# Reordering of deferred work in memory attention, the gate-projection block products, and the shared Strassen-style unit routine

A Trainium2 kernel in Tile, reviewed for correctness before it was run.

## The reference

~~~python
import jax, jax.numpy as jnp
from jax import lax
import numpy as np
D_MODEL = 1024
BATCH = 1
SEQ = 1024
DEPTH = 1
MEM_LEN = 256
CHUNK = 128
SG_GROUPS = 8
SG_GROUP_DIM = 64
SG_WIDTH = SG_GROUPS * SG_GROUP_DIM
MLA_HEADS = 8
MLA_NOPE = 64
MLA_ROPE = 32
MLA_V = 64
MLA_QK = MLA_NOPE + MLA_ROPE
MLA_Q_RANK = 384
MLA_KV_RANK = 256
MLA_WIDTH = MLA_HEADS * MLA_V
MEM_HEADS = 4
MEM_HEAD_DIM = 128
MEM_WIDTH = MEM_HEADS * MEM_HEAD_DIM
N_BRANCH = 3
D_FF = 2816
ROPE_BASE = 10000.0
EPS = 1e-6
Q_BLOCK = 128
NEG = -1e30
COL_U = 0
COL_V = COL_U + SG_WIDTH
COL_CQ = COL_V + SG_WIDTH
COL_CKV = COL_CQ + MLA_Q_RANK
COL_KR = COL_CKV + MLA_KV_RANK
COL_QM = COL_KR + MLA_ROPE
COL_GATE = COL_QM + MEM_WIDTH
IN_COLS = COL_GATE + N_BRANCH * D_MODEL
kernel_name = "hybrid_gated_sgu_mla_memxattn_macaron"
def rmsnorm(x, g):
    xf = x.astype(jnp.float32)
    y = xf * lax.rsqrt(jnp.mean(xf * xf, axis=-1, keepdims=True) + EPS)
    return (y * g.astype(jnp.float32)).astype(x.dtype)
def layernorm(x, g, b):
    xf = x.astype(jnp.float32)
    mu = jnp.mean(xf, axis=-1, keepdims=True)
    xc = xf - mu
    y = xc * lax.rsqrt(jnp.mean(xc * xc, axis=-1, keepdims=True) + EPS)
    return (y * g.astype(jnp.float32) + b.astype(jnp.float32)).astype(x.dtype)
def rope(x, positions):
    half = x.shape[-1] // 2
    inv = ROPE_BASE ** (-jnp.arange(half, dtype=jnp.float32) / half)
    ang = positions.astype(jnp.float32)[:, :, None] * inv
    cos = jnp.cos(ang)[:, :, None, :]
    sin = jnp.sin(ang)[:, :, None, :]
    x1 = x[..., :half].astype(jnp.float32)
    x2 = x[..., half:].astype(jnp.float32)
    return jnp.concatenate([x1 * cos - x2 * sin, x2 * cos + x1 * sin], axis=-1).astype(x.dtype)
def swiglu(x, w_gu, w_down):
    g, u = jnp.split(x @ w_gu, 2, axis=-1)
    return (jax.nn.silu(g) * u) @ w_down
def spatial_gating(u, v, ln_g, ln_b, w_s, b_s):
    B, S, _ = v.shape
    nc = S // CHUNK
    v = layernorm(v, ln_g, ln_b).reshape(B, nc, CHUNK, SG_GROUPS, SG_GROUP_DIM)
    causal = jnp.tril(jnp.ones((CHUNK, CHUNK), dtype=bool))
    w = jnp.where(causal[None], w_s, jnp.zeros_like(w_s))
    mixed = jnp.einsum('gts,bcsgd->bctgd', w, v) + b_s.T[None, None, :, :, None]
    return u * mixed.reshape(B, S, SG_WIDTH)
def causal_block_attention(q, k, v):
    B, S, H, Dqk = q.shape
    Dv = v.shape[-1]
    nb = S // Q_BLOCK
    scale = Dqk ** -0.5
    qb = q.reshape(B, nb, Q_BLOCK, H, Dqk).transpose(1, 0, 2, 3, 4)
    kpos = jnp.arange(S)
    def one_block(args):
        i, qi = args
        s = jnp.einsum('bqhd,bkhd->bhqk', qi, k).astype(jnp.float32) * scale
        qpos = i * Q_BLOCK + jnp.arange(Q_BLOCK)
        mask = kpos[None, :] <= qpos[:, None]
        s = jnp.where(mask[None, None], s, NEG)
        p = jax.nn.softmax(s, axis=-1)
        return jnp.einsum('bhqk,bkhd->bqhd', p.astype(v.dtype), v)
    out = lax.map(one_block, (jnp.arange(nb), qb))
    return out.transpose(1, 0, 2, 3, 4).reshape(B, S, H * Dv)
def mla(c_q, c_kv, k_rope, positions, cq_norm, w_uq, ckv_norm, w_ukv, q_norm, k_norm):
    B, S, _ = c_q.shape
    q = (rmsnorm(c_q, cq_norm) @ w_uq).reshape(B, S, MLA_HEADS, MLA_QK)
    q = rmsnorm(q, q_norm)
    q = jnp.concatenate([q[..., :MLA_NOPE], rope(q[..., MLA_NOPE:], positions)], axis=-1)
    kv = (rmsnorm(c_kv, ckv_norm) @ w_ukv).reshape(B, S, MLA_HEADS, MLA_NOPE + MLA_V)
    k_nope, v = kv[..., :MLA_NOPE], kv[..., MLA_NOPE:]
    k_pe = jnp.broadcast_to(k_rope[:, :, None, :], (B, S, MLA_HEADS, MLA_ROPE))
    k = rmsnorm(jnp.concatenate([k_nope, k_pe], axis=-1), k_norm)
    k = jnp.concatenate([k[..., :MLA_NOPE], rope(k[..., MLA_NOPE:], positions)], axis=-1)
    return causal_block_attention(q, k, v)
def memory_attention(q_m, mem, mem_norm, w_kv, q_norm, k_norm):
    B, S, _ = q_m.shape
    q = rmsnorm(q_m.reshape(B, S, MEM_HEADS, MEM_HEAD_DIM), q_norm)
    kv = rmsnorm(mem, mem_norm) @ w_kv
    M = mem.shape[1]
    k = rmsnorm(kv[..., :MEM_WIDTH].reshape(B, M, MEM_HEADS, MEM_HEAD_DIM), k_norm)
    v = kv[..., MEM_WIDTH:].reshape(B, M, MEM_HEADS, MEM_HEAD_DIM)
    s = jnp.einsum('bshd,bmhd->bhsm', q, k).astype(jnp.float32) * (MEM_HEAD_DIM ** -0.5)
    p = jax.nn.softmax(s, axis=-1)
    return jnp.einsum('bhsm,bmhd->bshd', p.astype(v.dtype), v).reshape(B, S, MEM_WIDTH)
def setup_inputs(seed: int = 0) -> dict:
    key = jax.random.key(seed)
    ks = iter(jax.random.split(key, 40))
    def nrm(shape, scale):
        return jax.random.normal(next(ks), shape, jnp.float32) * scale
    def gain(n):
        return 1.0 + nrm((DEPTH, n), 0.05)
    L = DEPTH
    d = D_MODEL
    x = nrm((BATCH, SEQ, d), 1.0)
    mem = nrm((BATCH, MEM_LEN, d), 1.0)
    offset = jax.random.randint(next(ks), (BATCH, 1), 0, 1024, dtype=jnp.int32)
    positions = offset + jnp.arange(SEQ, dtype=jnp.int32)[None, :]
    return {
        "x": x,
        "mem": mem,
        "positions": positions,
        "ffn1_norm": gain(d),
        "ffn1_w_gu": nrm((L, d, 2 * D_FF), d ** -0.5),
        "ffn1_w_down": nrm((L, D_FF, d), D_FF ** -0.5),
        "mix_norm": gain(d),
        "w_in": nrm((L, d, IN_COLS), d ** -0.5),
        "b_gate": nrm((L, N_BRANCH * d), 0.02),
        "sg_ln_g": gain(SG_WIDTH),
        "sg_ln_b": nrm((L, SG_WIDTH), 0.02),
        "sg_w": nrm((L, SG_GROUPS, CHUNK, CHUNK), 0.5 * CHUNK ** -0.5),
        "sg_b": 1.0 + nrm((L, SG_GROUPS, CHUNK), 0.1),
        "mla_cq_norm": gain(MLA_Q_RANK),
        "mla_w_uq": nrm((L, MLA_Q_RANK, MLA_HEADS * MLA_QK), MLA_Q_RANK ** -0.5),
        "mla_ckv_norm": gain(MLA_KV_RANK),
        "mla_w_ukv": nrm((L, MLA_KV_RANK, MLA_HEADS * (MLA_NOPE + MLA_V)), MLA_KV_RANK ** -0.5),
        "mla_q_norm": gain(MLA_QK),
        "mla_k_norm": gain(MLA_QK),
        "mem_norm": gain(d),
        "mem_w_kv": nrm((L, d, 2 * MEM_WIDTH), d ** -0.5),
        "mem_q_norm": gain(MEM_HEAD_DIM),
        "mem_k_norm": gain(MEM_HEAD_DIM),
        "w_branch_a": nrm((L, SG_WIDTH, d), SG_WIDTH ** -0.5),
        "w_branch_b": nrm((L, MLA_WIDTH, d), MLA_WIDTH ** -0.5),
        "w_branch_c": nrm((L, MEM_WIDTH, d), MEM_WIDTH ** -0.5),
        "w_out": nrm((L, d, d), d ** -0.5),
        "ffn2_norm": gain(d),
        "ffn2_w_gu": nrm((L, d, 2 * D_FF), d ** -0.5),
        "ffn2_w_down": nrm((L, D_FF, d), D_FF ** -0.5),
    }
def reference(x, mem, positions, ffn1_norm, ffn1_w_gu, ffn1_w_down, mix_norm, w_in, b_gate,
              sg_ln_g, sg_ln_b, sg_w, sg_b, mla_cq_norm, mla_w_uq, mla_ckv_norm, mla_w_ukv,
              mla_q_norm, mla_k_norm, mem_norm, mem_w_kv, mem_q_norm, mem_k_norm,
              w_branch_a, w_branch_b, w_branch_c, w_out, ffn2_norm, ffn2_w_gu, ffn2_w_down):
    B, S, _ = x.shape
    for l in range(DEPTH):
        x = x + 0.5 * swiglu(rmsnorm(x, ffn1_norm[l]), ffn1_w_gu[l], ffn1_w_down[l])
        h = rmsnorm(x, mix_norm[l])
        z = h @ w_in[l]
        u = jax.nn.gelu(z[..., COL_U:COL_V], approximate=False)
        v = jax.nn.gelu(z[..., COL_V:COL_CQ], approximate=False)
        y_a = spatial_gating(u, v, sg_ln_g[l], sg_ln_b[l], sg_w[l], sg_b[l])
        y_b = mla(z[..., COL_CQ:COL_CKV], z[..., COL_CKV:COL_KR], z[..., COL_KR:COL_QM], positions,
                  mla_cq_norm[l], mla_w_uq[l], mla_ckv_norm[l], mla_w_ukv[l],
                  mla_q_norm[l], mla_k_norm[l])
        y_c = memory_attention(z[..., COL_QM:COL_GATE], mem, mem_norm[l], mem_w_kv[l],
                               mem_q_norm[l], mem_k_norm[l])
        gates = jax.nn.sigmoid(z[..., COL_GATE:] + b_gate[l]).reshape(B, S, N_BRANCH, D_MODEL)
        merged = (gates[:, :, 0] * (y_a @ w_branch_a[l])
                  + gates[:, :, 1] * (y_b @ w_branch_b[l])
                  + gates[:, :, 2] * (y_c @ w_branch_c[l]))
        x = x + merged @ w_out[l]
        x = x + 0.5 * swiglu(rmsnorm(x, ffn2_norm[l]), ffn2_w_gu[l], ffn2_w_down[l])
    return x
_drawn_inputs = setup_inputs
def setup_inputs(seed=0):
    import zlib
    import numpy as np
    out = dict(_drawn_inputs(seed))
    spreads = {}
    factors = {'ffn1_norm': 2.752,
     'b_gate': 8.0,
     'sg_ln_g': 53.845,
     'sg_ln_b': 200.0,
     'mla_cq_norm': 8.0,
     'mla_ckv_norm': 8.0,
     'mla_q_norm': 8.0,
     'mla_k_norm': 8.0,
     'mem_norm': 8.0,
     'mem_q_norm': 8.0,
     'mem_k_norm': 8.0,
     'ffn2_norm': 3.354,
     'sg_b': 8.0}
    for name, (base, spread) in spreads.items():
        noise = np.random.default_rng([zlib.crc32(name.encode()), seed]).standard_normal(out[name].shape)
        drawn = base * np.exp(spread * noise) if base else spread * noise
        out[name] = __import__('jax').numpy.asarray(drawn.astype(out[name].dtype))
    for name, factor in factors.items():
        out[name] = (out[name] * factor).astype(out[name].dtype)
    return out
~~~

## The kernel before

This version passed the check below.

Parts that the change does not touch are left out, as marked.

~~~python
from contextlib import ExitStack, nullcontext
import concourse.bass as bass
import concourse.tile as tile
from concourse import mybir
from concourse._compat import with_exitstack
from concourse.masks import make_identity
F32 = mybir.dt.float32
F32R = mybir.dt.float32r
BF16 = mybir.dt.bfloat16
I32 = mybir.dt.int32
ACT = mybir.ActivationFunctionType
ALU = mybir.AluOpType
AXX = mybir.AxisListType.X
P = 128
D = 1024
S = 1024
DT = D // P
NT = S // P
F = 2816
FT = F // P
SGW = 512
SGG = 8
H = 8
NOPE = 64
ROPE = 32
QK = NOPE + ROPE
VD = 64
QR = 384
KVR = 256
MH = 4
MD = 128
ML = 256
EPS = 1e-6
NEG = -1e30
MAGIC = 1.5 * 2.0**23
ZQ = 3 * DT
ZU = ZQ + MH
ZC = ZU + SGW // P
ZB = ZC + 2
LW = KVR + ROPE + P
RW = (LW + SGW) // 2
RSQRT = 1573622528.0
class Kernel:
    def __init__(self, ctx, tc, a, out):
        self.tc, self.nc, self.a, self.out, self.last, self.hold, self.queue = tc, tc.nc, a, out, None, None, None
        pool = lambda name, bufs=1, **k: ctx.enter_context(tc.tile_pool(name=name, bufs=bufs, **k))
# ... lines 47 to 54 left out
    def h4(self, dt=F32):
        return self.hp.tile([P, 2, 512], dt, name="h4", tag="h", bufs=16)
# ... lines 57 to 59 left out
    def x4(self, dt=F32):
        return self.xp.tile([P, 2, 512], dt, name="x4", tag="x", bufs=10)
    def split_pair(self, room=None):
        return tuple((room or self.x4)(F32R).rearrange("p a w -> p (a w)") for _ in range(2))
    def raw(self):
        return self.wp.tile([P, D], F32, name="raw", tag="raw", bufs=3)
    def wide(self, tag):
        return self.wp.tile([P, D], F32R, name=tag, tag=tag, bufs=5)
    def row(self):
        return self.tp.tile([P, 512], F32, name="t", tag="t", bufs=6)
    def fetch(self, src, rooms=()):
        n, width = src.shape[1:]
        per, rooms = D // width, list(rooms)
# ... lines 73 to 92 left out
    def mm(self):
        return self.pm.tile([P, 2, 512], F32, name="mm", tag="mm", bufs=2)
    def single(self):
        return self.pm.tile([P, 512], F32, name="one", tag="one", bufs=4)
    def banks(self, name):
        return self.tc.tile_pool(name=name, bufs=1, space=bass.MemoryType.PSUM)
    def bank(self):
        return self.ps.tile([P, 512], F32, name="bank", tag="b", bufs=4)
# ... lines 101 to 119 left out
    def rsqrt_steps(self, v, n):
        nc = self.nc
        t = lambda dt, nm: self.small.tile([P, n], dt, name=nm, tag=nm)
# ... lines 123 to 137 left out
    def rms_steps(self, ss, n, width):
        v = self.small.tile([P, n], F32, name="rms_v", tag="rms_v")
# ... lines 140 to 152 left out
    def stat(self, nm, n):
        return self.small.tile([P, n], F32, name=nm, tag=nm)
    def bcast_row(self, pool, name, src, n, **k):
        t = pool.tile([P, n], F32, name=name, **k)
        self.nc.sync.dma_start(t, src.partition_broadcast(P))
        return t
    def constants(self):
        nc, const = self.nc, self.const
        self.ident = const.tile([P, P], F32, name="ident")
        make_identity(nc, self.ident)
        self.ones = const.tile([P, 1], F32, name="ones")
        nc.gpsimd.memset(self.ones, 1.0)
        warm = const.tile([P, 1], F32, name="warm")
# ... lines 166 to 170 left out
    def causal_mask(self, const):
        nc = self.nc
        ncols = NT * P
        self.mask = const.tile([P, ncols], F32, name="mask")
# ... lines 175 to 179 left out
    def late_constants(self):
        nc, a, const = self.nc, self.a, self.const
        def load(name, shape):
            t = const.tile(shape, F32, name="c_" + name)
# ... lines 184 to 191 left out
        self.gq_m = const.tile([P, 1], F32, name="gq_m")
        nc.gpsimd.tensor_scalar(self.gq_m, self.mq_g, -MD ** -0.5, None, op0=ALU.mult)
        self.pick = const.tile([P, 2], F32, name="pick")
# ... lines 195 to 199 left out
        for n in ("q", "k"):
            g = const.tile([QK, 1], F32, name=f"g_ev_{n}")
# ... lines 202 to 204 left out
            rope_g[n] = const.tile([P, ROPE], F32, name=f"rope_g_{n}")
            nc.sync.dma_start(rope_g[n], a[f"mla_{n}_norm"][NOPE:].partition_broadcast(P))
        pos = const.tile([P, NT], I32, name="pos_i")
        nc.sync.dma_start(pos, a["positions"])
        inv = const.tile([P, ROPE // 2], F32, name="inv")
# ... lines 210 to 212 left out
    def rope_tables(self, rope_g, pos_i, inv):
# ... lines 214 to 216 left out
        self.rope = {q: [const.tile([P, NT, half], F32, name=f"rope_{q}{i}") for i in range(4)] for q in ("q", "k")}
# ... lines 218 to 221 left out
        pos = const.tile([P, NT], F32, name="pos")
# ... lines 223 to 329 left out
    def after(self, i, first):
        self.tc.add_manual_dep(
# ... lines 332 to 348 left out
    def qkv(self, lat, asides, p1):
# ... lines 350 to 354 left out
        T = 2
        with tc.tile_pool(name="qkvp", bufs=1) as p:
            for i0 in range(0, NT, 2):
                k = p.tile([P, T, H, QK], F32, name="k", bufs=2)
                q = (p1 if i0 % 4 else p).tile([P, T, H, QK], F32, name="q")
# ... lines 360 to 457 left out
    def layer_norm(self, v, mark):
        nc = self.nc
        st = self.small.tile([P, 2, 6], F32, name="bn", tag="bn")
        mv = self.small.tile([P, 2, 2], F32, name="mv", tag="mv")
# ... lines 462 to 470 left out
    def sgu(self, rows, p, sink, aside):
        nc, a, tc = self.nc, self.a, self.tc
        v8 = lambda tag, hf, dt=F32R: (p if hf else self.pv).tile([P, 4, SGW], dt, name=tag)
# ... lines 474 to 541 left out
    def squares(self, srcs):
# ... lines 543 to 551 left out
        yield ts[0]
    def rounded(self, src, dst, scaled=None):
        nc = self.nc
        hi, lo = self.wide("whi"), self.wide("wlo")
# ... lines 556 to 559 left out
        yield
        if scaled:
            scaled(x)
        self.split(hi, lo, x)
        for d, t in zip(dst, (hi, lo)):
# ... lines 565 to 572 left out
    def weight_jobs(self):
        self.wkv = self.dram.tile([2, 4, 2, P, D], F32, name="wkv")
        jobs = [self.rounded(self.a["mem_w_kv"][g][:, 2 * c:2 * c + 2], self.wkv[g, c])
                for g in range(2) for c in range(4)]
        self.wqs = self.dram.tile([3, 2, P, H * QK], F32, name="wqs")
        self.wks = self.dram.tile([2, 2, P, D], F32, name="wks")
        self.wss = self.dram.tile([2, P, D], F32, name="wss")
# ... lines 580 to 595 left out
    def row_jobs(self):
        self.mrows = self.dram.tile([2, 2, P, D], F32, name="mrows")
        def scaled(n):
            def f(x):
                scale = self.norm_scale(self.m_r)
# ... lines 601 to 605 left out
            return f
        return [self.rounded(self.a["mem"][:, 4 * n:4 * n + 4], self.mrows[n], scaled(n)) for n in range(2)]
    def mem_squares(self):
        return self.squares([[(slice(0, P), self.a["mem"][:, 4 * n:4 * n + 4])] for n in range(2)])
    def mem_root(self, t):
# ... lines 611 to 613 left out
        self.m_r = self.const.tile([P, ML // P], F32, name="m_r")
# ... lines 615 to 618 left out
    def query_roots(self, pair, t):
# ... lines 620 to 623 left out
        if pair == 0:
            self.mq_r, self.mq_nr = (
                self.const.tile([P, NT * MH], F32, name=n).rearrange("p (t h) -> p t h", h=MH) for n in ("mq_r", "mq_nr"))
# ... lines 627 to 631 left out
    def latent_sums(self, t):
        self.cq_s = self.const.tile([P, NT], F32, name="cq_s")
        self.nc.vector.tensor_copy(self.cq_s, self.token_sums(t))
    def mem_rows(self):
        views = lambda ts: [t[:, i].rearrange("p (c m) -> p c m", m=ML)[:, c]
                            for t in ts for i in range(2) for c in range(2)]
        ts = [[self.h4(F32R) for _ in range(2)] for _ in range(2)]
        for t, src in zip(ts, self.mrows):
            for x, y in zip(t, src):
                self.nc.sync.dma_start(x.bitcast(F32).rearrange("p a w -> p (a w)"), y)
        return [views([t[i] for t in ts]) for i in range(2)]
    def mem_kv(self, mt, w):
# ... lines 644 to 651 left out
        ps = product(w + self.mem_weights(0, [None], 3))
        x = self.h4().rearrange("p a (h d) -> p a h d", h=MH)
        self.head_norm(x, [ps[:, 0], ps[:, 1]])
        kt, vv = (tuple(self.h4(F32R) for _ in range(2)) for _ in range(2))
        kt = tuple(t.rearrange("p a (b m) -> p (a b) m", b=2) for t in kt)
        w = self.mem_weights(1, [None] * 4)
# ... lines 658 to 664 left out
        yield
        self.split(vv[0], vv[1], ps)
        yield kt, vv
    def mem_weights(self, g, rooms, c0=0):
        out = []
        for c, room in enumerate(rooms):
            ts = room() if room else (self.wide("whi"), self.wide("wlo"))
            for t, src in zip(ts, self.wkv[g, c0 + c]):
                i = self.nc.sync.dma_start(t.bitcast(F32), src)
                if not room:
                    self.after(i, self.vd_mark)
            out += [tuple(t[:, i * 512:i * 512 + 512] for t in ts) for i in range(2)]
        return out
    def mem_queries(self, qs, half, first):
        c = slice(half * 512, half * 512 + 512)
        for ts, src in zip(qs, self.mq):
            for t, x in zip(ts, src):
                self.after(self.nc.sync.dma_start(t[:, c].bitcast(F32), x[:, c]), first)
    def mem_attention(self, qt, rooms, kt, vv, filler, after, aside):
        nc = self.nc
        r, nr = self.mq_r, self.mq_nr
        st = {}
        def scores(i, k):
            t = 2 * i + k
            sc = self.mm().rearrange("p a (b m) -> p (a b) m", b=2)
            for hh in range(MH):
                last = self.last
                first = self.mm3(
                    sc[:, hh], tuple(x[:, t * P:(t + 1) * P] for x in qt[hh]), tuple(x[:, hh] for x in kt),
                    True, True)
                if i == hh == 0:
                    self.after(first, last)
            mx = self.stat("m_mx", MH)
            nc.vector.tensor_reduce(mx, sc, axis=AXX, op=ALU.min)
            nc.vector.tensor_tensor(mx, mx, r[:, t], op=ALU.mult)
            pr = rooms[t % len(rooms)]
            sm = self.stat("m_sm", MH)
            for hh in range(MH):
                nc.scalar.activation(
                    pr[:, hh], sc[:, hh], ACT.Exp, bias=mx[:, hh:hh + 1], scale=nr[:, t, hh:hh + 1],
                    accum_out=sm[:, hh:hh + 1])
            rs = self.stat("m_rs", MH)
            nc.vector.reciprocal(rs, sm)
            nc.gpsimd.tensor_tensor(pr, pr, rs.unsqueeze(2).to_broadcast([P, MH, ML]), op=ALU.mult)
            st[i, k] = pr
        def turn(i, k):
            if k == 0:
                st[i] = [tuple(self.wide(n).rearrange("p (h q) -> p h q", h=MH) for n in ("whi", "wlo")) for _ in range(2)]
            pr = st.pop((i, k))
            for m in range(2):
                self.to_feature4(
                    tuple(t[:, :, k * P:(k + 1) * P] for t in st[i][m]),
                    [pr[:, hh, m * P:(m + 1) * P] for hh in range(MH)])
        def value(i):
            pt = st.pop(i)
            for pair in range(MH // 2):
                o = self.bank().rearrange("p (b q) -> p b q", b=2)
                for hh in (2 * pair, 2 * pair + 1):
                    for m in range(2):
                        s = tuple(t[:, m, hh * MD:(hh + 1) * MD] for t in vv)
                        self.mm3(o[:, hh % 2], s, tuple(t[:, hh] for t in pt[m]), m == 0, m == 1)
                for hh in (2 * pair, 2 * pair + 1):
                    self.split(*(t[:, 2 * i * P:2 * (i + 1) * P] for t in yt[hh]), o[:, hh % 2])
        S, T, V = scores, turn, value
        R = lambda: aside(behind=self.last)
        F = lambda: next(filler, None)
        Q = lambda half: self.mem_queries(qt, half, self.sig_mark)
        def A():
            self.hold = after
            F()
            self.hold = None
        yt = [self.split_pair(self.h4) for _ in range(MH)]
        for f, *x in (
                (A,), (A,), (Q, 0), (S, 0, 0), (A,), (Q, 1), (R,), (S, 0, 1), (F,), (F,), (T, 0, 0), (S, 1, 0), (F,), (T, 0, 1), (S, 1, 1),
                (F,), (V, 0), (F,), (T, 1, 0), (S, 2, 0), (F,), (T, 1, 1), (S, 2, 1), (F,), (V, 1), (F,), (T, 2, 0),
                (S, 3, 0), (F,), (T, 2, 1), (S, 3, 1), (F,), (V, 2), (F,), (T, 3, 0), (F,), (T, 3, 1), (F,), (V, 3)):
            f(*x)
        for _ in filler:
            pass
        return yt
    def to_feature4(self, dst, srcs):
        b = self.bank().rearrange("p (c t) -> p c t", c=4)
        for k, s in enumerate(srcs):
            self.nc.tensor.transpose(b[:, k], s, self.ident)
        self.split(dst[0], dst[1], b)
    def attention(self):
        nc, tc = self.nc, self.tc
        scale = QK ** -0.5
        vv = [self.h4(F32R).rearrange("p a (x s d) -> p (a x) s d", s=2, d=VD) for _ in range(NT)]
        for i in range(0, NT, 2):
            raw = self.raw().rearrange("p (t d) -> p t d", t=2)
            nc.sync.dma_start(raw, self.vd[:, i:i + 2])
            for t in range(2):
                v = vv[i + t]
                for o in range(2):
                    src = raw[:, t].rearrange("p (x o d) -> p x o d", o=2, d=VD)[:, :, o]
                    d = v.rearrange("p (x o) s d -> p x o s d", o=2)[:, :, o]
                    self.split(d[:, :, o], d[:, :, 1 - o], src)
        yt, st, qkt, pair, ysum, inv = [], {}, {}, {}, {}, {}
        with tc.tile_pool(name="att", bufs=1) as p:
            self.causal_mask(p)
# ... lines 766 to 768 left out
            def prepare(h):
                if h % 2 == 0:
                    for d, n in ((self.qd, "aq"), (self.kd, "ak")):
                        pair[n] = p.tile([P, NT, 2 * QK], F32, name=n, bufs=1)
                        nc.sync.dma_start(pair[n], d[h // 2])
                    yt.append(self.split_pair())
                qkt[h] = [tuple(x[:QK] for x in self.split_pair(self.h4)) for _ in range(2)]
                for i in range(0, NT, 4):
                    for n, dst in (("k", qkt[h][1]), ("q", qkt[h][0])):
# ... lines 778 to 782 left out
            def scores(h, j):
                qt, kt = qkt[h]
                prs = []
                if h % 2 == 0 and j == 0:
                    inv[h // 2] = self.small.tile([P, 2, NT], F32, name="a_rs", tag="a_rs")
                rs = inv[h // 2][:, h % 2, 2 * j:2 * j + 2]
                mx, = (self.stat(x, 2) for x in ("a_mx",))
                ns = []
                for t in range(2):
                    i = 2 * j + t
                    n = {0: 256, 4: 768}.get(i, (i + 1) * P)
                    sc = self.mm().rearrange("p a b -> p (a b)")
                    for c0 in range(0, n, 512):
                        c = slice(c0, min(n, c0 + 512))
                        self.mm3(
                            sc[:, c], tuple(x[:, i * P:(i + 1) * P] for x in qt),
                            tuple(x[:, c] for x in kt), True, True)
                    pr = p.tile([P, (i + 1) * P], F32, name=f"pr{i}", bufs=1)
                    m, m0 = (i + 1) * P, (NT - 1 - i) * P
                    nc.vector.tensor_tensor_reduce(
                        out=pr[:, :m], in0=sc[:, :m], in1=self.mask[:, m0:m0 + m], scale=1.0, scalar=-NEG,
                        op0=ALU.add, op1=ALU.min, accum_out=mx[:, t:t + 1])
                    ns.append(m)
                    prs.append(pr)
                for t, (pr, n) in enumerate(zip(prs, ns)):
                    nc.scalar.activation(
                        pr[:, :n], pr[:, :n], ACT.Exp, bias=mx[:, t:t + 1], scale=-1.0, accum_out=rs[:, t:t + 1])
                st[h, j] = prs
            def turn(h, j):
                prs, out = st[h, j], []
                for c in range(j + 1):
                    if c % 2 == 0:
# ... lines 815 to 828 left out
                    out += [(kk, tuple(x[:, s * 2 * P:(s + 1) * 2 * P] for x in dst)) for s, kk in enumerate(order)]
                st[h, j] = out
            def value(h, j):
                o = self.bank()[:, :2 * P]
                pts = st.pop((h, j))
                for n, (kk, pt) in enumerate(pts):
                    w = vv[kk][:, h].rearrange("p s d -> p (s d)")
# ... lines 836 to 839 left out
                if h % 2 == 0 and j % 2 == 0:
                    ysum[h // 2, j // 2] = p.tile([P, 4 * P], F32, name="ysum", bufs=3)
# ... lines 842 to 845 left out
                if h % 2 and j % 2:
                    b = self.bank()
                    w = self.row()
                    rs = self.small.tile([P, 2, 4], F32, name="a_inv", tag="a_inv")
# ... lines 850 to 865 left out
            for n in range(len(steps) + 2):
# ... lines 867 to 873 left out
                if 0 <= n - 1 < len(steps):
                    turn(*steps[n - 1])
                if n >= 2:
                    value(*steps[n - 2])
        return yt
    def mixer(self, lat):
        nc, tc, a = self.nc, self.tc, self.a
        dt = lambda shape, n: self.dram.tile(shape, F32, name=n)
# ... lines 882 to 885 left out
        def asides():
            lat.turn(1)
            self.mem_t = self.mem_rows()
            yield
            pair = lambda: self.split_pair(self.h4)
            self.mem_w = self.mem_weights(0, [pair] * 3)
            yield
# ... lines 893 to 898 left out
        with tc.tile_pool(name="pv", bufs=1) as self.pv:
# ... lines 900 to 904 left out
            with tc.tile_pool(name="q1", bufs=1) as p1:
                last = self.qkv(lat, asides(), p1)
                with tc.tile_pool(name="sgu", bufs=1) as p:
                    yc = self.sgu(lat.v, p, sink_a, last)
        each = [(d, f) for d in range(DT) for f in range(2)]
        first = [(d, f) for f in range(2) for d in range(4)]
        self.branch_pairs(2, yc, md, self.x4, first + each[8:], sink_c)
        yb = self.attention()
        merged = [self.hrows() for _ in range(2)]
# ... lines 914 to 916 left out
    def project(self, merged, norm, sink):
        nc, a = self.nc, self.a
        tasks = []
        for half in range(2):
            for c in range(DT):
# ... lines 922 to 929 left out
                if tasks:
                    tasks.pop(0)()
            tasks = norm.first() if half == 0 else tasks
        for t in tasks:
# ... lines 934 to 941 left out
    def run(self):
        nc, tc, a = self.nc, self.tc, self.a
        x1d, x2d = (self.dram.tile([2, DT // 2, P, 2, 512], F32, name=n) for n in ("x1d", "x2d"))
# ... lines 945 to 951 left out
        with tc.tile_pool(name="f1", bufs=1) as fp, self.banks("f1ps") as self.pm:
            self.constants()
            g_ffn1 = self.const.tile([P, DT], F32, name="g_ffn1")
# ... lines 955 to 963 left out
            norm = OpNorm(self, rows, lambda: self.g_mix)
            gates = Gates(self, a["w_gate"], fp, norm)
            def sink(half, c):
                add = norm.square(half, c)
                keep(x1d, rows, half, c)
                return add
            def root():
                norm.root(0)
            def turn():
                norm.turn(0)
                scale = self.row()
                nc.scalar.copy(scale, norm.s[0])
                norm.s[0] = scale
            do = lambda f, *x: lambda: f(*x)
            sums = []
            def step(n):
                if not sums:
                    sums.append(gates.sum_steps(1))
                for _ in range(n):
                    next(sums[0], None)
            E = mybir.EngineType
            with tc.manual_schedule(engines={E.PE, E.SP, E.DVE, E.Activation}):
                ffn.down(
                    rows, lambda half, p: from_input(rows, half, p), sink,
                    {(5, 2): [do(norm.tokens, 0), root], (5, 3): [turn]},
                    {(1, 0): [do(gates.first, 0)], (1, 4): [do(gates.sums, 0)],
                     (5, 3): [do(norm.high, 0), do(norm.low, 0)], (5, 4): [do(norm.apart, 0), do(gates.first, 1)],
                     (5, 5): [do(norm.high, 1)], (6, 0): [do(norm.low, 1)], (6, 1): [do(norm.apart, 1)],
                     (6, 2): [do(gates.turned, 0, "t", self.h4)], (6, 3): [do(step, 2)],
                     (6, 4): [do(gates.turned, 0, "a"), do(step, 3)]},
                    late)
                gates.units(
                    (0, 1), {0: gates.w0[0], 1: {}}, ([(1, "t")], [(0, "a")]),
                    [lambda: None, do(gates.fetch, 2, [self.x4, gates.w4])], third=(2, [self.x4, gates.w4], ()))
            latents = gates.run()
            self.sig, self.z, self.mq = gates.z, gates.z, gates.q
        with self.banks("mixps") as self.pm:
            merged = self.mixer(latents)
        with tc.tile_pool(name="f2", bufs=1) as fp, self.banks("f2ps") as self.pm:
            rows = Rows(self)
            for half in range(2):
                for p in range(DT // 2):
                    nc.sync.dma_start(rows.take(half, p), x1d[half, p])
            norm = OpNorm(self, rows, lambda: self.g_ffn2)
            ffn = SwiGLU(self, a["ffn2_w_gu"], a["ffn2_w_down"], fp, norm, 2)
            for f in range(2):
                ffn.fetch(f, [ffn.w4] * 4)
            self.project(merged, norm, lambda half, c: keep(x2d, norm.t, half, c))
            E = mybir.EngineType
            with tc.manual_schedule(engines={E.PE, E.DVE, E.Activation}):
                ffn.units(
                    (0, 1), (), ([(0, "a")], [(1, "a")]),
                    [lambda: None, lambda: ffn.fetch(2, [self.x4] * 2)],
                    turn=5, third=(2, None, [lambda: ffn.spill(0, ffn.w4, nc.vector)]), count=2)
            ffn.up(3)
            rows = Rows(self)
# ... lines 1020 to 1023 left out
class Rows:
    def __init__(self, k):
        self.k, self.t = k, {}
    def take(self, half, p):
        self.t[half, p] = t = self.k.x4()
        return t
    def __call__(self, half, c):
        return self.t[half, c // 2][:, c % 2]
class OpNorm:
    def __init__(self, k, rows, gain, scaled=False):
        self.k, self.x, self.t, self.gain, self.scaled = k, rows, rows, gain, scaled
        self.acc, self.r, self.s, self.op, self.rows = {}, {}, {}, {}, {}
        self.more = []
    def feed(self, half, c):
        self.square(half, c)()
    def square(self, half, c):
# ... lines 1040 to 1047 left out
        def keep():
            self.more.append(sq)
        add.keep = keep
        return add
    def tokens(self, half):
        k = self.k
        more, self.more = self.more, []
        self.s[half] = k.token_sums(self.acc.pop(half), late=k.last is not None, more=more)
    def root(self, half):
        self.r[half] = self.k.rms(self.s[half], 4, D)
    def sums(self, half):
        self.tokens(half)
        self.root(half)
    def turn(self, half):
        k = self.k
        self.s[half] = k.norm_scale(self.r[half], late=k.last is not None)
    def norm(self, half, p):
        t, s, v = self.t.t[half, p], self.s[half], self.k.nc.vector
        if self.scaled:
            v.tensor_tensor(t, t, s.unsqueeze(1).to_broadcast([P, 2, 512]), op=ALU.mult)
            return t
# ... lines 1069 to 1075 left out
    def put_later(self, name, p, src, room=None):
        k = self.k
        hi, lo = ((room or k.h4)(F32R) for _ in range(2))
        self.op.setdefault(name, {})[p] = (hi, lo)
        return k.split_later(hi, lo, src)
    def first(self):
        return [lambda: self.sums(0), lambda: self.turn(0), lambda: self.part(0), lambda: self.part(1)]
    def high(self, p):
        self.rows[p] = [self.norm(0, 2 + p)]
    def low(self, p):
        b12 = self.norm(0, p)
        self.k.nc.vector.tensor_tensor(b12, self.rows[p][0], b12, op=ALU.subtract)
        self.rows[p].append(b12)
    def apart(self, p):
        for name, x in zip(("b22", "t3"), self.rows.pop(p)):
            self.put(name, p, x)
    def part(self, p):
# ... lines 1093 to 1107 left out
class Seven:
# ... lines 1109 to 1111 left out
    def w4(self, dt=F32):
        return self.pool.tile([P, 2, 512], dt, name="w4", tag="w4", bufs=11)
    def raw(self):
        return self.k.raw().rearrange("p (a w) -> p a w", a=2)
    def fetch(self, f, rooms=None):
        t = [room() for room in rooms or [self.k.x4] * 4]
        for p in range(2):
            self.nc.sync.dma_start(t[p], self.w[f][:, 2 * p:2 * p + 2])
# ... lines 1120 to 1123 left out
    def sum_steps(self, f, rooms=None, order="3241"):
        self.quad[f] += [room() for room in (rooms or [self.k.x4] * 2)[:4 - len(self.quad[f])]]
        (a1, a2, sa, sb), v = self.quad[f], self.nc.vector
        a11, a12, a22, a21 = a1[:, 0], a1[:, 1], a2[:, 0], a2[:, 1]
# ... lines 1128 to 1130 left out
        for n, x in enumerate(order):
            d, p, q, op = of[x]
            i = v.tensor_tensor(d, p, q, op=op)
            if n == 0 and self.mark is not None:
                self.k.after(i, self.mark)
            yield
    def weights(self, f, part, room=None):
# ... lines 1138 to 1140 left out
    def weights_later(self, f, part, room=None):
        k, q = self.k, self.quad[f]
        src, names = {
            "a": (q[0], ("a11", "a12")), "s": (q[2:3], ("s2", "s1")), "t": (q[3:], ("s3", "s4")),
            "l": (q[1][:, :1], ("a22",))}[part]
        src, n = src[0] if part in "st" else src, len(names)
        hi, lo = (room(F32R) if room else k.wide(x).rearrange("p (a w) -> p a w", a=2) for x in ("whi", "wlo"))
        hi, lo = hi[:, :n], lo[:, :n]
# ... lines 1149 to 1156 left out
    def unit(self, f):
        for _ in self.unit_steps(f):
            pass
    def unit_steps(self, f, after=False):
        k, nc = self.k, self.nc
        w = self.made.pop(f, {})
        if not w:
            self.sums(f)
            w |= self.weights(f, "a")
        if "s2" not in w:
            w |= self.weights(f, "s")
        a, x, y = (k.single(), k.single(), k.bank()) if after else (k.bank(), k.single(), k.single())
        self.product(a, w, "a11", "b11")
        p1 = k.row()
        nc.scalar.copy(p1, a)
        if after:
            d, low = self.weights_later(f, "t")
        yield
# ... lines 1175 to 1177 left out
        yield
        if after:
            low()
            w |= d
        else:
            w |= self.weights(f, "t")
            while self.extra:
                self.extra.pop(0)()
        self.product(a, w, "a12", "b21", False)
        self.emit(f, 0, 1, None, a)
        self.product(x, w, "s1", "t1", False)
        v2 = k.row()
# ... lines 1190 to 1193 left out
        self.product(y, w, "s3", "t3")
        self.emit(f, 1, 0, v2, y)
        self.product(x, w, "s4", "b22", False)
        then = self.emit(f, 0, 0, p1, x)
        self.product(y, w, "a22", "t4", False)
        if then:
            then()
        self.emit(f, 1, 1, v1, y)
    def units(self, fs, w=(), fill=((), ()), asides=(), turn=6, third=None, count=3):
        k, nc, norm = self.k, self.nc, self.norm
# ... lines 1204 to 1206 left out
        def more(u, part):
            if names[part] not in w[u]:
                w[u] = {**w[u], **self.weights(u, part)}
        for u in fs:
            if u not in w:
                self.sums(u)
                w[u] = self.weights(u, "t")
        f, g = fs
        for u in fs:
            x[u], y[u] = ((k.single if u == f else k.bank)() for _ in range(2))
        known = 1 in norm.r
        for n, (u, (out, s, t), j) in enumerate(
                (u, p, j) for u in fs for p in ((y[u], "s3", "t3"), (x[u], "s4", "b22")) for j in range(4)):
            self.product(out, w[u], s, t, js=(j,))
            if n == count and not known:
# ... lines 1222 to 1225 left out
                for p in fill[1]:
                    more(*p)
            if n == turn and not known:
                norm.turn(1)
        def aside():
            if asides:
                asides.pop(0)()
        def put(name, src, room=None):
            for p in range(2):
# ... lines 1235 to 1242 left out
        put("b21", b21)
        for u in fs:
            a[u] = k.single()
            self.product(a[u], w[u], "a11", "b11")
        t2 = [norm.t2(p) for p in range(2)]
        for u in fs:
            p1[u] = k.row()
            nc.scalar.copy(p1[u], a[u])
            if u == f:
                more(f, "s")
        put("t2", t2, self.w4)
        aside()
        for u in fs:
            self.product(a[u], w[u], "a12", "b21", False)
        more(g, "s")
        t1 = [norm.t1(p) for p in range(2)]
        low1 = [norm.put_later("t1", p, t1[p], self.w4) for p in range(2)]
        low1[0]()
        for u in fs:
            d, low[u] = self.weights_later(u, "l")
            w[u] = {**w[u], **d}
        f3, rooms, amid = third
        self.made[f3], low3 = self.weights_later(f3, "a")
        for u in fs:
            self.emit(u, 0, 1, None, a[u])
        for u in fs:
            z[u] = k.bank()
            self.product(z[u], w[u], "s2", "t2")
        t4 = []
        for p, u in enumerate(fs):
            v1[u] = k.row()
            self.add(v1[u], p1[u], z[u])
            if p == 0:
                low1[1]()
            self.product(z[u], w[u], "s1", "t1", False)
            t4.append(norm.put_later("t4", p, norm.t4(p), k.x4))
        for p, u in enumerate(fs):
            low[u]()
            t4[p]()
            self.mark = self.add(p1[u], p1[u], z[u])
            self.emit(u, 1, 0, p1[u], y[u])
        for u in fs:
            self.product(y[u], w[u], "a22", "t4", False)
        low3()
        steps = self.sum_steps(f3, rooms, "3214")
        for _ in range(3):
            next(steps)
        d, low3 = self.weights_later(f3, "s")
        self.made[f3] |= d
        for _ in steps:
            pass
        then = [self.emit(f, 0, 0, p1[f], x[f], p1[f])]
        low3()
        then.append(self.emit(g, 0, 0, p1[g], x[g], p1[g]))
        steps = self.unit_steps(f3, True)
        next(steps)
        for t in then:
            if t:
                t()
        self.emit(f, 1, 1, v1[f], y[f])
        next(steps)
        self.emit(g, 1, 1, v1[g], y[g])
        next(steps)
        for u in fs:
            del self.quad[u]
        for t in amid:
# ... lines 1309 to 1311 left out
class Gates(Seven):
    def __init__(self, k, w, pool, norm):
        super().__init__(k, w, pool, norm)
        self.z = [k.dram.tile([P, 2, 512], F32, name=f"gate{i}") for i in range(ZB)]
        self.q = k.dram.tile([MH, 2, P, S], F32, name="mq")
        self.cq = k.dram.tile([2, 2, P, S], F32, name="cq")
        self.o, self.w0, self.rw, self.later = {}, {}, {}, []
    def first(self, f):
        x4, w4, raw = self.k.x4, self.w4, self.raw
        self.fetch(f, ([raw, raw, raw, x4], [w4, w4, x4, x4])[f])
    def turned(self, f, part, room=None):
        self.w0.setdefault(f, {}).update(self.weights(f, part, room))
    def emit(self, f, i, half, row, ps, into=None):
        k, n = self.k, 2 * f + i
        if n not in self.o:
            self.o[n] = [(self.w4 if n == 3 else self.raw)(), 0]
        o = self.o[n]
        d = o[0][:, half]
# ... lines 1330 to 1339 left out
        if o[1] == 2:
            t = self.o.pop(n)[0]
            self.nc.sync.dma_start(self.z[n], t)
            if ZQ <= n < ZU:
                self.later.append(lambda: self.parts(self.q[n - ZQ], t, k.gq_m))
            elif n >= ZC:
                self.later.append(lambda: self.parts(self.cq[n - ZC], t, k.g_cq[:, n - ZC:n - ZC + 1]))
    def parts(self, dst, t, gain):
        k = self.k
# ... lines 1349 to 1352 left out
    def run(self):
        k, norm, x4, w4 = self.k, self.norm, self.k.x4, self.w4
        units = [3, 4, ZQ // 2, 5, 6, ZQ // 2 + 1, 7, 8, ZC // 2, *range(9, ZQ // 2), ZU // 2, ZU // 2 + 1]
        rows, pairs, got = k.mem_squares(), [k.query_squares(self.z, p) for p in range(2)], []
# ... lines 1357 to 1360 left out
        E = mybir.EngineType
        with k.tc.manual_schedule(engines={E.PE}):
            for n, f in enumerate(units):
                self.fetch(f, [x4] * 4 if n % 2 == 0 else [x4, w4, x4, w4])
                last = f == units[-1]
                if last:
                    self.row_weights(range(5), [w4, x4, x4, x4, x4])
                self.extra += self.later[:1] + [lambda x=x: got.append(next(x)) for x in jobs.get(n, ())]
                del self.later[:1]
                steps = self.unit_steps(f)
                next(steps)
                if n in sums:
                    sums[n](got.pop())
                if last:
                    for _ in range(2):
                        next(steps)
                    self.row_weights(range(5, 8), [w4, w4, x4])
                for _ in steps:
                    pass
# ... lines 1380 to 1470 left out
class Latents:
    def __init__(self, k, src):
        self.k, self.src, self.v, self.xs, self.scaled = k, src, {}, {}, {}
        self.krs, self.cs = (k.const.tile([P, NT], F32, name=n) for n in ("krs", "cs"))
        self.eps = k.const.tile([P, 2, NT], F32, name="eps")
# ... lines 1476 to 1501 left out
    def load(self):
        k = self.k
        self.cq = [k.split_pair() for _ in range(2)]
        for ts, src in zip(self.cq, self.src):
            for t, x in zip(ts, src):
                k.nc.sync.dma_start(t.bitcast(F32), x)
    def turn(self, half, bank=None):
        k, xs = self.k, self.xs.pop(half)
        if half == 0:
# ... lines 1511 to 1517 left out
class SwiGLU(Seven):
    KT = FT // 2
    def __init__(self, k, w_gu, w_down, pool, norm, n):
        super().__init__(k, w_gu, pool, norm)
        self.w_down, self.hid = w_down, {}
        self.td = {
            i: k.dram.tile([P, self.KT, 512], F32, name=f"td{i}_{n}")
# ... lines 1525 to 1529 left out
    def gate(self, f, col, sg):
        h = self.hid[f][:, col]
        self.nc.vector.tensor_tensor(h, h, sg, op=ALU.mult)
    def emit(self, f, i, half, row, ps, into=None):
        silu = lambda out, x: self.nc.scalar.activation(out, x, ACT.Silu)
        h = self.hidden(f)[:, 1 - half]
# ... lines 1536 to 1684 left out
    def down(self, rows, load, sink, pre={}, post={}, aside=iter(())):
# ... lines 1686 to 1702 left out
        for n in range(len(loops)):
            for s in range(len(steps)):
                acts[n, s] = []
        def fetch(n, s):
            js = steps[s]
            for i in loops[n][2]:
# ... lines 1709 to 1766 left out
        def acc(c, half, b):
            nc.vector.scalar_tensor_tensor(x(half, c), in0=b, scalar=0.5, in1=x(half, c), op0=ALU.mult, op1=ALU.add)
        def plan(n, per, *fs):
            fs = [lambda c=c, f=f: f(c) for c in range(4) for f in fs]
            for i, f in enumerate(fs):
# ... lines 1772 to 1866 left out
def kernel(**inputs):
# ... lines 1868 to 1874 left out
    for name, arr in layout(inputs).items():
        arrays[f"in_{name}_dram"] = arr
        aps[name] = nc.dram_tensor(
            f"in_{name}_dram", arr.shape, _mybir.dt.from_np(arr.dtype), kind="ExternalInput"
        ).ap()
    out = nc.dram_tensor("out_0_dram", (DT, P, S), F32, kind="ExternalOutput").ap()
# ... lines 1881 to 1885 left out
~~~

## The change

The change moves work off critical stretches without altering any arithmetic. In memory attention, the leftover query work from the qkv stage is issued after the last score block, and each block's row minimum is ordered behind the previous block's scaling on the vector engine. In the gate projection, one operand sum moves to a later slot and the second half's norm scale is turned one product step earlier. In the shared unit routine, evacuation of the two `a` accumulators moves behind the `s2`/`s1` products, so that the vector and scalar engines serve the next operands first.

~~~diff
--- before.py
+++ after.py
@@ -682,9 +682,9 @@
                 self.after(self.nc.sync.dma_start(t[:, c].bitcast(F32), x[:, c]), first)
     def mem_attention(self, qt, rooms, kt, vv, filler, after, aside):
         nc = self.nc
         r, nr = self.mq_r, self.mq_nr
-        st = {}
+        st, scaled = {}, []
         def scores(i, k):
             t = 2 * i + k
             sc = self.mm().rearrange("p a (b m) -> p (a b) m", b=2)
             for hh in range(MH):
@@ -694,10 +694,12 @@
                     True, True)
                 if i == hh == 0:
                     self.after(first, last)
             mx = self.stat("m_mx", MH)
-            nc.vector.tensor_reduce(mx, sc, axis=AXX, op=ALU.min)
-            nc.vector.tensor_tensor(mx, mx, r[:, t], op=ALU.mult)
+            m = nc.vector.tensor_reduce(mx, sc, axis=AXX, op=ALU.min)
+            if scaled:
+                self.after(m, scaled.pop())
+            scaled.append(nc.vector.tensor_tensor(mx, mx, r[:, t], op=ALU.mult))
             pr = rooms[t % len(rooms)]
             sm = self.stat("m_sm", MH)
             for hh in range(MH):
                 nc.scalar.activation(
@@ -734,11 +736,11 @@
             F()
             self.hold = None
         yt = [self.split_pair(self.h4) for _ in range(MH)]
         for f, *x in (
-                (A,), (A,), (Q, 0), (S, 0, 0), (A,), (Q, 1), (R,), (S, 0, 1), (F,), (F,), (T, 0, 0), (S, 1, 0), (F,), (T, 0, 1), (S, 1, 1),
+                (A,), (A,), (Q, 0), (S, 0, 0), (A,), (Q, 1), (S, 0, 1), (F,), (F,), (T, 0, 0), (S, 1, 0), (F,), (T, 0, 1), (S, 1, 1),
                 (F,), (V, 0), (F,), (T, 1, 0), (S, 2, 0), (F,), (T, 1, 1), (S, 2, 1), (F,), (V, 1), (F,), (T, 2, 0),
-                (S, 3, 0), (F,), (T, 2, 1), (S, 3, 1), (F,), (V, 2), (F,), (T, 3, 0), (F,), (T, 3, 1), (F,), (V, 3)):
+                (S, 3, 0), (F,), (T, 2, 1), (S, 3, 1), (R,), (F,), (V, 2), (F,), (T, 3, 0), (F,), (T, 3, 1), (F,), (V, 3)):
             f(*x)
         for _ in filler:
             pass
         return yt
@@ -988,14 +990,14 @@
                     {(5, 2): [do(norm.tokens, 0), root], (5, 3): [turn]},
                     {(1, 0): [do(gates.first, 0)], (1, 4): [do(gates.sums, 0)],
                      (5, 3): [do(norm.high, 0), do(norm.low, 0)], (5, 4): [do(norm.apart, 0), do(gates.first, 1)],
                      (5, 5): [do(norm.high, 1)], (6, 0): [do(norm.low, 1)], (6, 1): [do(norm.apart, 1)],
-                     (6, 2): [do(gates.turned, 0, "t", self.h4)], (6, 3): [do(step, 2)],
+                     (6, 2): [do(gates.turned, 0, "t", self.h4)], (6, 3): [do(step, 1)],
                      (6, 4): [do(gates.turned, 0, "a"), do(step, 3)]},
                     late)
                 gates.units(
                     (0, 1), {0: gates.w0[0], 1: {}}, ([(1, "t")], [(0, "a")]),
-                    [lambda: None, do(gates.fetch, 2, [self.x4, gates.w4])], third=(2, [self.x4, gates.w4], ()))
+                    [lambda: None, do(gates.fetch, 2, [self.x4, gates.w4])], turn=5, third=(2, [self.x4, gates.w4], ()))
             latents = gates.run()
             self.sig, self.z, self.mq = gates.z, gates.z, gates.q
         with self.banks("mixps") as self.pm:
             merged = self.mixer(latents)
@@ -1263,10 +1265,8 @@
             w[u] = {**w[u], **d}
         f3, rooms, amid = third
         self.made[f3], low3 = self.weights_later(f3, "a")
         for u in fs:
-            self.emit(u, 0, 1, None, a[u])
-        for u in fs:
             z[u] = k.bank()
             self.product(z[u], w[u], "s2", "t2")
         t4 = []
         for p, u in enumerate(fs):
@@ -1275,8 +1275,10 @@
             if p == 0:
                 low1[1]()
             self.product(z[u], w[u], "s1", "t1", False)
             t4.append(norm.put_later("t4", p, norm.t4(p), k.x4))
+        for u in fs:
+            self.emit(u, 0, 1, None, a[u])
         for p, u in enumerate(fs):
             low[u]()
             t4[p]()
             self.mark = self.add(p1[u], p1[u], z[u])
~~~

## The check

The check is the build for the chip, then a run in the instruction-level simulator with its race detector on. The run must end, and the outputs must be finite and agree with the reference within bounds. The ways it can end:

A. it passes
B. a data race: two accesses to the same memory (SBUF, PSUM or DRAM) that nothing orders, a PSUM bank conflict among them
C. a semaphore race: a wait that different increments can meet, or an increment or clear that is not ordered with a wait and can change what the wait sees
D. deadlock or hang: instructions wait on each other for ever, whether the build finds the cycle, the simulator stops, or the run times out
E. NaN or inf turns up in an output or on the way
F. wrong values: finite, but they differ from the reference by more than the check allows
G. a read of memory that was never written or still holds another tile's data, or an access out of bounds
H. the build refuses the kernel: no space, an operand or instruction that the hardware rules do not allow, or a check of the builder such as low-precision accumulation
I. the chip stops the program with an error

## The review, before the run

**Deferred qkv tail, `(R,)`.** This deserves the least trust, because the body behind `aside(behind=self.last)` is not shown.
- It now runs after `(S, 3, 1)` instead of after `(Q, 1)`. Whatever it holds therefore stays live across about ten filler steps, the score blocks, four complete `T` pieces and two `V` calls.
- The visible candidate is the last `q`. At `i0 = 6`, `p1 if i0 % 4 else p` picks `p1`, and that pool stays open around `sgu`. No later `q` is allocated there.
- The risk is a small statistic tile whose tag the filler reuses, or a temporary tag that the filler has filled by then. Either could be a slot deadlock at build, if the read that frees the slot stands behind the waiting write.
- The old position already survived `mem_kv` with its `head_norm`, plus three filler steps, so the closure tolerates reuse of the common tags.
- `wide` has 5 buffers per tag. At the new place `st[2]` is live, which is two `whi` and two `wlo`. `(V, 2)` reads it for the last time before `T` for block 3 takes two more of each.
- `qd` is read in `attention`, after `sgu` returns, so the store still precedes the load in code and is tracked.
- `vd_mark` is already used by `mem_weights` inside `mem_kv`, before this point, so `R` does not define it.
- `self.last` is now a matmul of `scores(3, 1)`. It is earlier in code than `R`, so that edge points forward.

**New order edge in `scores`.**
- `self.after(m, scaled.pop())` places the reduce of block t behind the scaling of block t-1. The list holds at most one entry, and the eight calls run in code order.
- That scaling needs only its own reduce and `r[:, t]`, written earlier in `gates.run`, so there is no cycle.
- The edge adds order only. The reduce-to-scale and scale-to-`Exp` dependencies on `mx` are still tracked as data.

**`step` counts.**
- `sum_steps` performs one operation per `next`, and order `"3241"` has four. The calls were 2+3, with one spare; they are now 1+3 = 4, so all four sums are issued.
- Nothing visible follows the loop, so leaving the generator unfinished is harmless.
- `turned(0, "a")` reads `quad[0]`, not `quad[1]`. The consumers `more(1, "t")` and `more(g, "s")` come later, in `units`.
- Delaying the second sum delays one `x4` first write and no release that anything between needs.

**`turn=5`.**
- Tokens and root belong to the `n == count` branch, with `count=3`. The fp32 call in the second feed-forward already uses a gap of three; here the gap is two.
- `n = 5` and `n = 6` both fall inside `x[f]`'s group, and `y[g]`'s bank is first written at `n = 8`. PSUM occupancy is the same; the tensor engine can only wait longer for the root.
- The Trainium skill's PSUM page says `first_mm` clears bits only in its own bank. A scale product in another bank therefore leaves `x[f]`'s open group alone.

**Moved `emit(u, 0, 1, None, a[u])`.**
- In PSUM, `x[f]`, `y[f]`, `a[f]`, `a[g]` fill the four `single` slots, and `x[g]`, `y[g]`, `z[f]`, `z[g]` fill the four `bank` slots.
- The crossed code allocates only `k.bank()`, `k.row()` and operand rooms, never a `single`. The next singles belong to `unit_steps(f3, True)`, first written after the emits, so the later release is in time.
- No product writes `a[u]` between the `a12` product and the emit. The value is complete, and `p1` was copied before it.
- Gate outputs take `raw` for n = 0 and 2, then n = 1, while n = 3 takes `w4`. That first-write order is unchanged, because these emits still precede `emit(u, 1, 0, ...)`. `low[f]()` still frees the raw `a22` source before n = 1.
- For the feed-forward, the hidden tile is allocated later than the `t4` highs. Live counts of its tag in the crossed stretch can only fall, and the final set is the same.
- With manual engine order, no instruction in that stretch waits on the emit.

**Numerics, shapes and layout.** No operand, shape or dtype changes. Partial sums are added in the same order.

Chances: A 0.80, B 0.03, C 0.01, D 0.10, E 0.005, F 0.02, G 0.015, H 0.015, I 0.005.

Forecast: A

## The result

The version passed the check. It also gave the right result on a Trainium2 chip.

## An earlier try

An earlier version of this change deadlocked:

~~~text
DeadlockException: Deadlock detected!
Tile x4_4917 (needed by I-5068, InstTensorTensor from kernel.py::1135) is waiting for a slot of tag 'x' of pool 'xp' (bufs=10); all of that tag's slots are held by x4_3675, x4_3720, x4_3742, x4_3788, x4_3832, x4_3876, x4_3931, x4_3957, x4_4004, x4_4918.
If the tiles on a line above must be live at the same time, raise bufs= for their tag or give some of them another tag.
  line 1883, in kernel: with _tile.TileContext(nc, schedule_with_timeline_sim=True) as tc:
~~~

From that version to this one:

~~~diff
--- before.py
+++ after.py
@@ -985,19 +985,19 @@
                     next(sums[0], None)
             E = mybir.EngineType
             with tc.manual_schedule(engines={E.PE, E.SP, E.DVE, E.Activation}):
                 ffn.down(
                     rows, lambda half, p: from_input(rows, half, p), sink,
                     {(5, 2): [do(norm.tokens, 0), root], (5, 3): [turn]},
                     {(1, 0): [do(gates.first, 0)], (1, 4): [do(gates.sums, 0)],
                      (5, 3): [do(norm.high, 0), do(norm.low, 0)], (5, 4): [do(norm.apart, 0), do(gates.first, 1)],
                      (5, 5): [do(norm.high, 1)], (6, 0): [do(norm.low, 1)], (6, 1): [do(norm.apart, 1)],
-                     (6, 2): [do(step, 2), do(gates.turned, 0, "t", self.h4)],
+                     (6, 2): [do(gates.turned, 0, "t", self.h4)], (6, 3): [do(step, 1)],
                      (6, 4): [do(gates.turned, 0, "a"), do(step, 3)]},
                     late)
                 gates.units(
                     (0, 1), {0: gates.w0[0], 1: {}}, ([(1, "t")], [(0, "a")]),
                     [lambda: None, do(gates.fetch, 2, [self.x4, gates.w4])], turn=5, third=(2, [self.x4, gates.w4], ()))
             latents = gates.run()
             self.sig, self.z, self.mq = gates.z, gates.z, gates.q
         with self.banks("mixps") as self.pm:
             merged = self.mixer(latents)
~~~

## Which parts matter

Each of these was run through the same check:

- the change without its part at lines 698 to 699 (from `nc.vector.tensor_reduce(mx, sc, axis=AXX, op=ALU.min)`) of the kernel before: passed the check
- the change without its part at lines 738 to 740 (from `(A,), (A,), (Q, 0), (S, 0, 0), (A,), (Q, 1), (R,), (S, 0, 1), (F,), (F`) of the kernel before: passed the check

## Why

**The x slots around `step`.** The earlier try decides this place.

- Its message names `kernel.py::1135`. The sum line in `sum_steps` counts to 1133 in the kernel before, and the change adds two lines in `scores`. So the waiter is `i = v.tensor_tensor(d, p, q, op=op)`.
- The pair x4_4917 and x4_4918 fits the last two rooms of `[w4, w4, x4, x4]`, made together in `gates.first(1)`. `weights_later` reads `q[3:]` as s3, s4 and `q[2:3]` as s2, s1. The default order `"3241"` then first writes `q[3]` in its first step and `q[2]` in its second. That matches 4918 holding a slot while 4917 waits.
- Nine slots were already taken. Eight `Rows` tiles plus the one x4 in `[raw, raw, raw, x4]` of `first(0)` make nine. This identification is a count, not printed by the tool.
- Code order in that try: `first(0)` made the holder's tile at `(1, 0)`; its slot was taken at its first write, presumably in `gates.sums(0)` at `(1, 4)`, whose body is left out. At `(6, 2)`, `do(step, 2)` came first and `do(gates.turned, 0, "t", self.h4)` second. The second sum was the waiter. It needed an eleventh slot of `bufs=10`, and the visible read that lets `quad[0]`'s x4 go stood behind it. `E.DVE` is in the hand-ordered engine list, so the later read could not be moved ahead of the waiter. The engines of `split_later` are left out above, so this last link is inferred.
- In the passing version `turned(0, "t")` comes first at `(6, 2)`, then `step(1)` at `(6, 3)` and `step(3)` at `(6, 4)`. The count is nine, then eight, then nine, then ten. The total of steps is four, so no sum is lost.

**`turn=5`.** The statement `if n == turn and not known:` runs at n = 5, after the branch `if n == count and not known:` at n = 3. `norm.turn(1)` reads `self.r[half]`, so a turn placed before the root would find no entry. `y[g]` is first written at n = 8 and `x[g]` at n = 12, so the bank tag has the same room at n = 5 as at n = 6.

**The moved `emit(u, 0, 1, None, a[u])`.** Nothing writes `a[u]` between the `"a12"` product and the emit, so the value is the same. The crossed code, as far as it is shown, takes `k.bank()` and `k.row()` but no `k.single()`. The next singles are in `unit_steps(f3, True)`, after the emits. Had the emits slipped past the first step of that unit, `a[f]`, `a[g]` and `y[f]` would still hold three of the four singles there; `y[f]` goes only with `self.emit(f, 1, 1, v1[f], y[f])`, after that step (not run). Rows `p1` and `v1` of both units are now live at the emit. The untouched `self.emit(u, 1, 0, p1[u], y[u])` already ran with the same four live.

**The edge in `scores`.** `self.after(m, scaled.pop())` points from an instruction earlier in code to a later one, so by itself it closes no cycle of dependencies. The version without it passed, so passing does not need it.

**`(R,)`.** The version with `(R,)` left at its old place passed too. Both positions hold. `self.last` is read when `R` runs, so what it names was issued earlier in code in either case.

**Not settled.** Moving `turned` first and cutting the count from two to one were changed together. By the count either alone should remove that wait, because `step(1)` before `turned` needs ten slots and `step(2)` after it also needs ten. Neither was run with the rest of the change, though the kernel before passed with the second form. `turn=5` and the moved emits were not run alone.

## On a chip

A simulator pass alone does not show the real timing of the engines; the Trainium skill's PSUM page says the hardware neither arbitrates nor stalls on a bank collision, which bears on the moved emits that read PSUM near running matmuls. For this version the run on a Trainium2 chip gave the right result, which answers the question for that run; no timing figures are shown.

## The review in hindsight

The forecast was right. The step that carried most weight was the slot argument: "Delaying the second sum delays one `x4` first write and no release that anything between needs", together with "1+3 = 4, so all four sums are issued". The earlier try shows that first write to be the critical one.

The review did not work that place out in numbers. It never set eight rows, one x4 of `quad[0]` and two of `quad[1]` against `bufs=10`, and it did not say that `turned(0, "t", self.h4)` must stand ahead of the second sum. It named `(R,)` as the least trusted place instead. The runs show that either position of `(R,)` passes, while the x tag had no slot to spare.

There is a small miscount. Between the old and new places of `(R,)` the list has six `(T, ...)` entries, not "four complete `T` pieces"; the "about ten filler steps" are nine `(F,)` entries. The conclusion does not depend on it.

On the moved emits, the review counted PSUM slots well but not the row tag with its six buffers, where at least four rows are now live.

## What to carry to other kernels

When a change moves the first write of a tile on a hand-ordered engine, count the live tiles of its tag at that point against `bufs`, and find the read that frees the next slot. That read must not stand behind the waiting write. A generator of steps can take a new slot at one step and none at the next, so work out which step first writes which tile. Check that the step calls still add up to the whole.
